# A change to a kernel

A Trainium2 kernel in Tile. Each change is traced through the code before it is run; then its result is given, and at the end why.

## The inputs

From the reference program:

~~~python
D_MODEL = 1024
BATCH = 1
SEQ = 256
DEPTH = 1
HEAD_DIM = 64
N_SWA_HEADS = 8
N_SWA_KV = 2
WINDOW = 128
BLOCK = 128
N_DSA_HEADS = 4
N_IDX_HEADS = 4
IDX_DIM = 64
TOPK_MAX = 256
N_MEM_HEADS = 4
MEM_LEN = 256
N_BRANCH = 3
D_FF = 4 * D_MODEL
ROPE_THETA = 10000.0
EPS = 1e-6
SWA_WIDTH = N_SWA_HEADS * HEAD_DIM
SWA_KV_WIDTH = N_SWA_KV * HEAD_DIM
DSA_WIDTH = N_DSA_HEADS * HEAD_DIM
MEM_WIDTH = N_MEM_HEADS * HEAD_DIM
IN_SPLITS = (SWA_WIDTH, SWA_KV_WIDTH, SWA_KV_WIDTH,
             DSA_WIDTH, HEAD_DIM, HEAD_DIM,
             N_IDX_HEADS * IDX_DIM, IDX_DIM, N_IDX_HEADS,
             MEM_WIDTH, N_BRANCH * D_MODEL)
D_IN = sum(IN_SPLITS)
DEPTH_2 = 2
N_A_LAYERS = DEPTH_2 // 2
N_B_LAYERS = DEPTH_2 - N_A_LAYERS
DN_ALPHA = (2.0 * DEPTH_2) ** 0.25
DN_BETA = (8.0 * DEPTH_2) ** -0.25
LN_EPS = 1e-5
FFN_DIM = int(math.ceil(8 * D_MODEL / 3 / 256)) * 256
SGU_HIDDEN = 4 * D_MODEL
SGU_HALF = SGU_HIDDEN // 2
SGU_GROUPS = 8
SGU_CHUNK = 128
N_HEADS = 16
def setup_inputs(seed=0):
    out = dict(first_inputs(seed))
    for name, value in second_inputs(seed + 1).items():
        if name != "x":
            out[name + "_2"] = value
    return out
def setup_inputs(seed=0):
    import zlib
    import numpy as np
    out = dict(_drawn_inputs(seed))
    spreads = {}
    factors = {'g_mix': 3.291,
     'b_gate': 8.0,
     'sinks': 23.624,
     'g_mem': 8.0,
     'g_mlp': 3.131,
     'g_final': 2.758,
     'rel_table_2': 4.062,
     'sgu_ln_g_2': 8.0,
     'sgu_ln_b_2': 51.02,
     'sgu_b_s_2': 4.737,
     'cmp_b1_2': 22.891}
    for name, (base, spread) in spreads.items():
        noise = np.random.default_rng([zlib.crc32(name.encode()), seed]).standard_normal(out[name].shape)
        drawn = base * np.exp(spread * noise) if base else spread * noise
        out[name] = jnp.asarray(drawn.astype(out[name].dtype))
    for name, factor in factors.items():
        out[name] = (out[name] * factor).astype(out[name].dtype)
    return out
~~~

## The kernel

This version passes the check below. Parts that the changes do not touch are left out, as marked.

~~~python
import math
from contextlib import ExitStack
import numpy as np
import concourse.bass as bass
import concourse.tile as tile
from concourse import mybir
import concourse._compat as _compat
def _quiet(msg, *args, **kwargs):
    pass
_compat.warn_once_per_call_stack = _quiet
_compat.log.warn_once_per_call_stack = _quiet
try:
# ... lines 13 to 19 left out
OP = mybir.AluOpType
AX = mybir.AxisListType
S = 256
D = 1024
KT = 8
EPS = 1e-6
LN_EPS = 1e-5
ALPHA = float(np.float32(4.0 ** 0.25))
BIG = 1e30
REPL = -3e38
# ... lines 30 to 41 left out
def flat(t):
    return t.rearrange("p a b -> p (a b)")
# ... lines 44 to 47 left out
    cols, parts, n = {}, [], 0
# ... lines 49 to 65 left out
        cols[name] = (n, n + a.shape[1])
# ... lines 67 to 127 left out
    def get(self, w, r0, nk, c0, c1, pump=True):
        if self.dry:
            ap = w[r0:r0 + nk * 128, c0:c1].rearrange("(k p) n -> p k n", p=128)
            self.specs.append((ap, nk, c1 - c0))
            return [(Null(), Null()), (Null(), Null())]
        self.i += 1
        if pump or self.np < self.i:
            self.pump()
        return self.t.pop(self.i - 1)
class Ker:
    def __init__(self, tc, nc, I, C, ccols, out, specs):
        self.tc, self.nc, self.I, self.C, self.cc, self.out, self.specs = tc, nc, I, C, ccols, out, specs
        self.dry = specs is None
    def pool(self, name, bufs=1, **k):
        return Null() if self.dry else self.tc.tile_pool(name=name, bufs=bufs, **k)
# ... lines 143 to 160 left out
    def bank(self, tag="u"):
        return self.ps.tile([128, 512], F32, name=tag, tag=tag)
    def big(self, shape, dt=F32):
        return self.bp.tile(shape, dt, name="big", tag="big")
    def med(self, shape, dt=F32):
        return self.mp.tile(shape, dt, name="med", tag="med")
    def t2(self, shape, dt=F32):
        return self.tp.tile(shape, dt, name="t2", tag="t2")
    def small(self, n=1, name="s"):
        return self.sm.tile([128, n], F32, name=f"{name}{n}", tag=f"{name}{n}")
# ... lines 171 to 177 left out
    def cst(self, n):
        return self.c[n]
    def col(self, n, k):
        g, r = self.vec[n]
        return self.vt[g][:, r + k:r + k + 1]
# ... lines 183 to 187 left out
    def vectors(self, names, q):
        nc, I = self.nc, self.I
        v = self.med([128, 128])
        r = 0
        g = len(self.vt)
        for n in names:
            ap = I[n]
            ap = ap.rearrange({1: "a -> a", 2: "a b -> (a b)", 3: "a b c -> (a b c)"}[len(ap.shape)])
            m = ap.shape[0] // 128
            q.dma_start(v[r:r + m], ap.rearrange("(r p) -> r p", p=128))
            self.vec[n] = (g, r)
            r += m
        t = self.cp.tile([128, r], F32, name=f"vt{g}")
        self.vt.append(t)
        def put():
            ps = self.bank()
            nc.tensor.transpose(ps[:, :r], v[:r], self.ident[:r, :r])
            nc.scalar.copy(t, ps[:, :r])
        return put
    def mm3(self, out, lh, ll, rh, rl, start, stop, **k):
        mm = self.nc.tensor.matmul
        mm(out, lh, rh, start=start, stop=False, **k)
# ... lines 210 to 221 stand in the diff
        nk = KT // len(ws)
        for wh, wl in ws:
            for i in range(nk):
                self.mm3(out, xh[:, k, ts], xl[:, k, ts], wh[:, i], wl[:, i], k == 0, k == KT - 1)
                k += 1
    def down(self, w, hh, hl, acc, t, first, last):
        ts = slice(t * 128, (t + 1) * 128)
        mm = self.nc.tensor.matmul
        for k, (wh, wl) in enumerate(w):
            st, en = first and k == 0, last and k == 1
            for a, b, s, e in ((hh, wh, st, False), (hh, wl, False, False), (hl, wh, False, en)):
                for n in range(2):
# ... lines 234 to 240 stand in the diff
                    self.mm3(acc[t][n][:, c0:c1], hh[:, k, ts], hl[:, k, ts], wh[:, 0, ns], wl[:, 0, ns], False,
                             i == 1 and k == 1, skip_group_check=c0 > 0)
# ... lines 243 to 249 stand in the diff
            nc.vector.tensor_scalar(y.bitcast(I32), nh.bitcast(I32), -0.5, 519526879.0, op0=OP.mult, op1=OP.add)
# ... lines 251 to 258 stand in the diff
        mvs = [self.stats(x, D, part, pin) for x in xs]
        nhs = [self.small(name="nh") for _ in xs]
        for mv, nh in zip(mvs, nhs):
            nc.vector.tensor_scalar(nh, mv[:, 0:1], mv[:, 0:1], mv[:, 1:2], op0=OP.mult, op1=OP.add)
        for nh in nhs:
            nc.vector.tensor_scalar(nh, nh, -0.5, -0.5 * EPS, op0=OP.mult, op1=OP.add)
        for x, n, y in zip(xs, ns, self.rsqrt(nhs)):
            for h in range(2):
                hs = slice(h * 512, (h + 1) * 512)
                nc.vector.tensor_scalar(n[:, hs], x[:, hs], y, None, op0=OP.mult)
    def stats(self, x, width, part=None, pin=False):
        nc = self.nc
        cuts = [0, 512, 768, 1024] if width == D else list(range(0, width + 1, 512))
        m = len(cuts) - 1
        st, mv = self.small(m * 6, "bst"), self.small(2, "bmv")
        for i, (c0, c1) in enumerate(zip(cuts, cuts[1:])):
            if part:
                part(c0, c1)
            b = nc.vector.bn_stats(st[:, 6 * i:6 * i + 6], x[:, c0:c1])
            if pin and i == 0:
                self.pin(b)
        nc.vector.bn_aggr(mv, st)
        return mv
    def ln_rows(self, x, width, part=None):
        nc = self.nc
        mv, nh = self.stats(x, width, part), self.small(name="nh")
        nc.vector.tensor_scalar(nh, mv[:, 1:2], -0.5, -0.5 * LN_EPS, op0=OP.mult, op1=OP.add)
        y, = self.rsqrt([nh])
        for c in range(0, width, 512):
            nc.vector.tensor_scalar(x[:, c:c + 512], x[:, c:c + 512], mv[:, 0:1], y, op0=OP.subtract, op1=OP.mult)
    def norm_T(self, n, t, g, b, x, act=False):
        nc = self.nc
        xh, xl = x
        ts = slice(t * 128, (t + 1) * 128)
        y = self.med([128, KT, 128])
        for h in range(4):
# ... lines 295 to 298 left out
            for j in range(2):
# ... lines 300 to 306 left out
                elif sc:
                    nc.scalar.activation(y[:, k], p, AF.Identity, scale=g(k), bias=b(k))
                else:
                    nc.vector.tensor_scalar(y[:, k], p, g(k), b(k), op0=OP.mult, op1=OP.add)
        for h in range(4):
# ... lines 312 to 318 stand in the diff
        self.first(B, 0)
        if nxt:
            next(nxt)
        self.first(A, 1)
        if nxt:
            next(nxt)
        end = self.first(B, 1)
        if not nxt:
# ... lines 327 to 337 stand in the diff
            return f(t)
        with self.tc.high_priority(100):
            return f(t)
    def accs(self):
        return [[self.bank("acc") for _ in range(2)] for _ in range(2)]
    def ff(self, x, ups, act, wd, acc, hooks={}):
        nc, W = self.nc, self.W
        xh, xl = x
        n = wd.shape[0] // 256
        m = 2 // len(ups)
        c1 = 256 * m
        def dn(c, pump=True):
            return W.get(wd, c * 256, 2, 0, D, pump)
        nk = KT // m
        ws = [W.get(ups[0], 0, nk, 0, c1)]
# ... lines 353 to 359 left out
        rows = []
        for t in range(2):
            ps = self.bank()
            for u in range(len(ups)):
                self.row(pcs[u * np_:(u + 1) * np_], xh, xl, ps[:, u * c1:(u + 1) * c1], t)
            rows.append(ps)
            yield
# ... lines 367 to 388 stand in the diff
            q.append((h, l))
            if c in hooks:
                hooks[c]()
# ... lines 392 to 396 left out
        ws = [dn(n - 2), dn(n - 1)]
# ... lines 398 to 417 left out
    def hl(self):
        return (self.t2([128, 2, S], F32R), self.t2([128, 2, S], F32R))
# ... lines 420 to 430 left out
        c1 = 6.28125
# ... lines 432 to 446 left out
    def rope(self, P, c0, nh, out, tmp, o0=0, paired=False):
# ... lines 448 to 466 left out
    def pair_T(self, src, dst, scale=1.0):
        ps = self.bank()
# ... lines 469 to 471 left out
    def heads(self, H, nk, score, mask, init, nm, den, vop):
        nc = self.nc
        nb = nk // 128
        G = min(H, 8 // nb)
        po = self.bank("acc")
        for h0 in range(0, H, G):
# ... lines 478 to 503 left out
            for h in range(h0, h0 + G):
                for b in range(nb):
                    nc.tensor.matmul(po[:, h * 64:(h + 1) * 64], PT[:, (h - h0) * nb + b], vop(h, b),
                                     start=b == 0, stop=b == nb - 1)
# ... lines 508 to 538 stand in the diff
            if i % 3 == 0:
                nc.vector.tensor_copy(PT[:, :n], pt[:, :n])
            else:
                nc.scalar.copy(PT[:, :n], pt[:, :n])
# ... lines 543 to 553 stand in the diff
        for i in range(n + 3):
            if i < n:
                front(i)
# ... lines 557 to 561 left out
        for _ in side:
            pass
    def scale_heads(self, out, po, f, H):
        v = lambda a: a.rearrange("p (h d) -> p h d", d=64)
        self.nc.vector.tensor_mul(v(out), v(po), f[:, :, None].to_broadcast([128, H, 64]))
    def rows_T(self, rows, t, nt, oh, ol, step=1, tag="acc"):
        nc = self.nc
        ts = slice(t * 128, (t + 1) * 128)
        for j0 in range(0, nt, 4):
            m = min(4, nt - j0)
            ps = self.bank(tag)
            for j in range(m):
                nc.tensor.transpose(ps[:, j * 128:(j + 1) * 128], rows[:, (j0 + j) * 128:(j0 + j + 1) * 128], self.ident)
            v = ps.rearrange("p (j s) -> p j s", s=128)[:, :m, ::step]
            o = oh[:, j0:j0 + m, ts]
            nc.scalar.copy(o, v)
            nc.vector.tensor_sub(ol[:, j0:j0 + m, ts], v, o.bitcast(F32))
    def proj_out(self, wd, h, acc, hooks={}):
        W = self.W
        n = wd.shape[0] // 256
        dn = lambda c: W.get(wd, c * 256, 2, 0, D)
        hs = [h(0), h(1)]
# ... lines 584 to 589 left out
        ws = [dn(n - 2), dn(n - 1)]
# ... lines 591 to 595 left out
    def blocks(self):
        nc, I = self.nc, self.I
        with ExitStack() as es:
            p = es.enter_context(self.pool("b1"))
            self.tp = es.enter_context(self.pool("t2", 7))
# ... lines 601 to 632 stand in the diff
        for h in range(2):
            hs = slice(h * 512, (h + 1) * 512)
# ... lines 635 to 667 stand in the diff
                       acc, hooks)
    def chain(self, R, merge):
        I = self.I
        acc = self.accs()
# ... lines 672 to 687 stand in the diff
        if self.dump("ah0", lambda t: X[:, t]):
            return
        s, X, x, acc = step(s, self.ln_bound(X, acc, 0, 1, 1.0), lambda x, acc: self.ffn(x, 0, 1, acc))
        if self.dump("ah1", lambda t: X[:, t]):
            return
        s, X, x, acc = step(s, self.ln_bound(X, acc, 0, 2, 0.5), lambda x, acc: self.kv_ffn(x, acc))
        if self.dump("ah2", lambda t: X[:, t]):
            return
        s, X, x, acc = step(s, self.ln_bound(X, acc, 1, 0, 0.5), lambda x, acc: self.nsa(x, acc))
        if self.dump("ah3", lambda t: X[:, t]):
            return
        s, X, x, acc = step(s, self.ln_bound(X, acc, 1, 1, 1.0), lambda x, acc: self.ffn(x, 1, 1, acc))
# ... lines 700 to 703 left out
        nc, I, W = self.nc, self.I, self.W
        w_in = I["sgu_w_in_2"][0]
        H = 2048
# ... lines 707 to 714 left out
        ws = W.get(w_in, 0, 4, H, H + 512)
        yield
        ws = ws + W.get(w_in, 512, 4, H, H + 512, False)
# ... lines 718 to 722 left out
        ws = self.med([128, 8, 128])
# ... lines 724 to 765 left out
    def toeplitz(self):
        nc, I = self.nc, self.I
# ... lines 768 to 771 left out
        ps = self.bank()
# ... lines 773 to 779 left out
        for i in range(2):
            tp = self.big([128, 8, 256])
            if not self.dry:
                src = bass.AP(tensor=scr.tensor, offset=scr.offset + i * 8 * 384, ap=[[1, 128], [384, 8], [1, 256]])
                nc.scalar.dma_start(tp, src)
            out.append(tp)
        return out
# ... lines 787 to 799 stand in the diff
        yield
        ws = ws + W.get(kvw, 512, 4, 0, 512, False)
        for t in range(2):
            row(ws, 0, t)
            yield
        W.pump()
        for j in range(1, 3):
# ... lines 807 to 817 stand in the diff
                for g in range(2):
                    for t in range(2):
# ... lines 820 to 841 stand in the diff
                nc.scalar.copy(T[:64, gs], ps[:64])
                nc.vector.tensor_copy(T[64:, gs, :S - 1], ps[64:, :, 1:])
            heads_T(slot, put)
            flt = self.med([128, 16, 4, 15])
            if self.dry:
                src = Null()
            else:
                t0 = T[:]
                src = bass.AP(tensor=t0.tensor, offset=t0.offset, ap=[list(t0.ap[0]), [2, 16], [S, 4], [16, 15]])
# ... lines 851 to 853 left out
        def compress():
# ... lines 855 to 890 left out
            for g in range(4):
                for f in range(2):
                    nc.tensor.matmul(ps[:, g * 64:(g + 1) * 64], hr[:, f, g].rearrange("p a b -> p (a b)"),
                                     self.w2[:, 1, f], start=f == 0, stop=f == 1)
# ... lines 895 to 901 stand in the diff
    def nsa(self, x, acc):
        nc, I, W = self.nc, self.I, self.W
        wq = I["nsa_w_qg_2"][0]
        qT = self.big([128, KT, S])
        tp = self.toeplitz()
        ws = W.get(wq, 0, 4, 0, 512)
        yield
        ws = ws + W.get(wq, 512, 4, 0, 512, False)
        rows = []
        for t in range(2):
            ps = self.bank()
            self.row(ws, *x, ps, t)
            r = self.t2([128, 512], F32)
            nc.scalar.copy(r, ps)
# ... lines 916 to 921 stand in the diff
        ws = W.get(wq, 0, KT, 1024, 1072)
        gn = self.p2.tile([48, 2, 128], F32, name="gn")
        ga = self.p2.tile([128, 2, 48], F32, name="ga")
        ps = self.bank()
# ... lines 926 to 929 left out
        ps = self.bank()
# ... lines 931 to 934 left out
        for c in range(2):
            ps = self.bank()
            for f in range(2):
                for t in range(2):
# ... lines 939 to 951 stand in the diff
        for t in range(2):
            nc.vector.memset(ec[t], 0.0)
        def compressed(t):
            nn = 15 if t else 7
            c0 = 31 if t else 159
            e = ec[t][:, :, :nn]
            ps = self.bank()
# ... lines 959 to 964 stand in the diff
                nc.vector.tensor_add(e[:, 8 * i:8 * i + 8], v[:, 8 * i:8 * i + 8, :nn],
                                     tp[i][:, :, c0:c0 + 16 * (nn - 1) + 1:16])
            nm, den = self.small(16, "nmc"), self.small(16, "denc")
# ... lines 968 to 983 left out
            for i in range(2):
                po = self.bank()
                for g in range(2):
                    nc.tensor.matmul(po[:, g * S:(g + 1) * S], pc[:, 2 * i + g], flat(self.vc[:, 2 * i + g]),
                                     start=True, stop=True)
# ... lines 989 to 1027 stand in the diff
        nc, I, W = self.nc, self.I, self.W
        w_in, wm = I["w_in"][0], I["w_mem_kv"][0]
        sl = lambda t: slice(t * 128, (t + 1) * 128)
        R = self.big([128, 2, D])
# ... lines 1032 to 1034 left out
        self.load_cst(names, self.cp.tile([128, 257], F32, name="cst"))
        self.ident = self.cst("ident")
        put = [self.vectors(("g_mix", "g_mem"), nc.scalar)]
        nc.sync.dma_start(R[:, 1], I["x"][0, 128:])
        if not self.dry:
            for _ in range(4):
                W.load()
        self.load_cst(("swa", "causal", "inv"), p.tile([128, 800], F32, name="cstp"))
# ... lines 1043 to 1050 stand in the diff
        ps = [self.bank("acc") for _ in range(2)]
        def half(ws, j, t):
            for i in range(4):
                wh, wl = ws[i // 2]
# ... lines 1055 to 1106 left out
        hb = lambda h: slice(64 * (h % 2), 64 * (h % 2) + 64)
# ... lines 1108 to 1111 left out
        vd = p.tile([128, 2, 64], F32, name="vd")
# ... lines 1113 to 1124 left out
        kdT = p.tile([128, S], F32, name="kdT")
# ... lines 1126 to 1133 left out
        isc = p.tile([128, 384], F32, name="isc")
        madd = p.tile([128, 384], F32, name="madd")
        TK = [(0, 0, 128), (1, 128, 256)]
        for t, o, nk in TK:
# ... lines 1138 to 1149 left out
            nc.vector.tensor_sub(isc[:, os_], isc[:, os_], self.cst("causal")[:, os_])
        nm = [self.med([128, D]) for _ in range(2)]
# ... lines 1152 to 1165 left out
        mv = p.tile([128, 2, S], F32, name="mv")
        w = W.get(w_in, 0, KT, 1476, 1732)
        ps = self.bank()
        self.up(w, *x, ps)
        nc.scalar.activation(flat(qmT), ps, AF.Copy, scale=-0.125)
        w = W.get(wm, 0, KT, 0, 256)
        ps = self.bank()
# ... lines 1173 to 1177 left out
        for j in range(4):
            self.pair_T(lambda t: Rq[:, t, j * 128:(j + 1) * 128], qsT[:, j], -0.125)
        rowproj(wm, 256, 512, m, mv)
# ... lines 1181 to 1200 stand in the diff
        def attend(H, TKs, qk, vop, mask, init, oh, ol, sinks=None):
            for t, o, nk in TKs:
                nm, den = self.small(8, "nm"), self.small(8, "den")
                po = banks[cnt[0] % 2]
                cnt[0] += 1
                def done(t=t, nm=nm, den=den, po=po):
                    if sinks is not None:
                        e = self.small(8, "es")
                        nc.vector.tensor_add(e, nm, sinks)
                        nc.scalar.activation(e, e, AF.Exp)
                        nc.vector.tensor_add(den, den, e)
                    rc = self.small(8, "rc")
                    nc.vector.reciprocal(rc[:, :H], den[:, :H])
                    o_rows = self.t2([128, 512], F32)
# ... lines 1215 to 1236 stand in the diff
            fs = slice(2 * c, 2 * c + 2)
            for br, (wp, nk, k0) in enumerate((("w_proj_swa", 4, 0), ("w_proj_dsa", 2, 0), ("w_proj_mem", 2, 2))):
                h, l = oh[min(br, 1)], ol[min(br, 1)]
                g = flat(gate[br][:, fs])
# ... lines 1241 to 1263 left out
def program(nc, arrays, stop=None):
    aps = {}
    for name, a in arrays.items():
        aps[name] = nc.dram_tensor(f"in_{name}_dram", a.shape, mybir.dt.from_np(a.dtype), kind="ExternalInput").ap()
    out = nc.dram_tensor("out_0_dram", (1, S, D), F32, kind="ExternalOutput").ap()
    _, cols = consts()
    C = aps.pop("consts")
# ... lines 1271 to 1282 left out
~~~

## The check

Each version is built for the chip and then run in the instruction-level simulator with its race detector on. The run must end, and the outputs must be finite and agree with the reference within bounds. A version can fail by a data race, a semaphore race, a deadlock, NaN or inf, wrong values, a read of memory that it has not written, or a refusal by the build. The simulator fills memory that was never written with NaN and refuses most reads of bytes that still belong to an earlier tile. Tile gives a tile its slot at its first write; tiles of one tag take their slots in the order in which the code first writes them, while other ready work may be reordered; a deadlock over slots is found when the kernel is built.

## Change 1, to the kernel above

~~~diff
--- before.py
+++ after.py
@@ -210,12 +210,17 @@
         mm(out, lh, rl, start=False, stop=False, **k)
         mm(out, ll, rh, start=False, stop=stop, **k)
     def up(self, w, xh, xl, ps):
+        for _ in self.up_steps(w, xh, xl, ps):
+            pass
+    def up_steps(self, w, xh, xl, ps):
         for f in range(2):
             o = ps[:, f * S:(f + 1) * S]
             fs = slice(f * 128, (f + 1) * 128)
             for k in range(KT):
                 wh, wl = w[k // 4]
                 self.mm3(o, wh[:, k % 4, fs], wl[:, k % 4, fs], xh[:, k], xl[:, k], k == 0, k == KT - 1)
+                if k % 4 == 3:
+                    yield
     def row(self, ws, xh, xl, out, t):
         ts = slice(t * 128, (t + 1) * 128)
         k = 0
@@ -234,7 +239,7 @@
                     mm(acc[t][n], a[:, k, ts], b[:, 0, n * 512:(n + 1) * 512], start=s, stop=e)
     def down_last(self, ws, hs, acc, t):
         ts = slice(t * 128, (t + 1) * 128)
-        for n, c0, c1 in ((0, 0, 512), (1, 0, 256), (1, 256, 512)):
+        for n, c0, c1 in ((0, 0, 512), (1, 0, 512)):
             for i, (w, (hh, hl)) in enumerate(zip(ws, hs)):
                 for k, (wh, wl) in enumerate(w):
                     ns = slice(n * 512 + c0, n * 512 + c1)
@@ -243,7 +248,7 @@
     def split(self, h, l, x):
         self.nc.scalar.copy(h, x)
         return self.nc.vector.tensor_sub(l, x, h.bitcast(F32))
-    def rsqrt(self, nhs):
+    def rsqrt(self, nhs, side=iter(())):
         nc = self.nc
         ys = [(nh, self.small(name="nwy"), self.small(name="nwa")) for nh in nhs]
         for nh, y, a in ys:
@@ -251,8 +256,12 @@
         for _ in range(3):
             for nh, y, a in ys:
                 nc.vector.tensor_scalar(a, y, y, nh, op0=OP.mult, op1=OP.mult)
+            next(side, None)
             for nh, y, a in ys:
                 nc.vector.tensor_scalar(y, a, 1.5, y, op0=OP.add, op1=OP.mult)
+            next(side, None)
+        for _ in side:
+            pass
         return [y for nh, y, a in ys]
     def rms_rows(self, xs, ns, part=None, pin=False):
         nc = self.nc
@@ -312,7 +321,7 @@
             ks = slice(2 * h, 2 * h + 2)
             end = self.split(xh[:, ks, ts], xl[:, ks, ts], y[:, ks])
         return end
-    def weave(self, prev, A, B, C, nxt):
+    def weave(self, prev, A, B, nxt):
         next(prev)
         self.first(A, 0)
         next(prev)
@@ -327,11 +336,9 @@
             return
         next(nxt)
         if self.dry:
-            C()
             next(nxt)
         else:
             with self.tc.issue_after(end.ins):
-                C()
                 next(nxt)
     def first(self, f, t):
         if self.dry:
@@ -367,22 +374,20 @@
         W.pump()
         y = [act(ps[:, :c1], ps[:, c1:], 1) for ps in rows]
         q = []
+        for i in range(m):
+            h, l = self.hl()
+            ps = self.bank()
+            for f in range(2):
+                for t in range(2):
+                    o = f * S + t * 128
+                    nc.tensor.transpose(ps[:, o:o + 128], y[t][:, (2 * i + f) * 128:(2 * i + f + 1) * 128], self.ident)
+            self.split(flat(h), flat(l), ps)
+            q.append((h, l))
         for c in range(m, n):
             ws = [W.get(w, 0, KT, c * 256, (c + 1) * 256) for w in ups]
             pss = [self.bank() for _ in ups]
             for w, ps in zip(ws, pss):
                 self.up(w, xh, xl, ps)
-            if c == m:
-                for i in range(m):
-                    h, l = self.hl()
-                    ps = self.bank()
-                    for f in range(2):
-                        for t in range(2):
-                            o = f * S + t * 128
-                            nc.tensor.transpose(ps[:, o:o + 128], y[t][:, (2 * i + f) * 128:(2 * i + f + 1) * 128],
-                                                self.ident)
-                    self.split(flat(h), flat(l), ps)
-                    q.append((h, l))
             yv = act(pss[0], pss[-1], 0)
             h, l = self.hl()
             self.split(flat(h), flat(l), yv)
@@ -508,31 +513,35 @@
         return po
     def attention(self, units, score_bank, pts, side=iter(())):
         nc = self.nc
+        width = lambda u: sum(p[0] for p in u[1])
         groups = []
         for u in units:
-            nb = u[0] // 128
-            if groups and groups[-1][0][0] == u[0] and len(groups[-1]) * nb < 4:
+            if groups and groups[-1][0][1][0][0] == u[1][0][0] and sum(map(width, groups[-1])) + width(u) <= 512:
                 groups[-1].append(u)
             else:
                 groups.append([u])
         es, PTs = {}, {}
         def front(i):
             e = es[i] = self.t2([128, 512])
-            for j, (nk, score, mask, init, nm, den, v, out, done) in enumerate(groups[i]):
+            c = 0
+            for score, parts, done in groups[i]:
                 ps = score_bank()
-                score(ps[:, :nk])
-                ej = e[:, j * nk:(j + 1) * nk]
-                if mask is None:
-                    nc.vector.tensor_reduce(nm, ps[:, :nk], axis=AX.X, op=OP.min)
-                    src = ps[:, :nk]
-                else:
-                    nc.vector.tensor_tensor_reduce(ej, ps[:, :nk], mask, 1.0, init, op0=OP.add, op1=OP.min,
-                                                   accum_out=nm)
-                    src = ej
-                nc.scalar.activation(ej, src, AF.Exp, bias=nm, scale=-1.0, accum_out=den)
+                score(ps)
+                o = 0
+                for nk, mask, init, nm, den, v, out in parts:
+                    src = ps[:, o:o + nk]
+                    ej = e[:, c:c + nk]
+                    if mask is None:
+                        nc.vector.tensor_reduce(nm, src, axis=AX.X, op=OP.min)
+                    else:
+                        nc.vector.tensor_tensor_reduce(ej, src, mask, 1.0, init, op0=OP.add, op1=OP.min, accum_out=nm)
+                        src = ej
+                    nc.scalar.activation(ej, src, AF.Exp, bias=nm, scale=-1.0, accum_out=den)
+                    o += nk
+                    c += nk
         def middle(i):
             e, pt = es.pop(i), pts[i % 2]
-            n = len(groups[i]) * groups[i][0][0]
+            n = sum(map(width, groups[i]))
             for c in range(0, n, 128):
                 nc.tensor.transpose(pt[:, c:c + 128], e[:, c:c + 128], self.ident)
             PT = PTs[i] = self.t2([128, 512])
@@ -543,11 +552,12 @@
         def back(i):
             PT = PTs.pop(i)
             c = 0
-            for nk, score, mask, init, nm, den, v, out, done in groups[i]:
-                nb = nk // 128
-                for b in range(nb):
-                    nc.tensor.matmul(out, PT[:, c:c + 128], v(b), start=b == 0, stop=b == nb - 1)
-                    c += 128
+            for score, parts, done in groups[i]:
+                for nk, mask, init, nm, den, v, out in parts:
+                    nb = nk // 128
+                    for b in range(nb):
+                        nc.tensor.matmul(out, PT[:, c:c + 128], v(b), start=b == 0, stop=b == nb - 1)
+                        c += 128
                 if done:
                     done()
         n = len(groups)
@@ -601,32 +611,45 @@
             R, merge = self.mixers(p)
         es = ExitStack()
         with es:
-            self.tp = es.enter_context(self.pool("t2", 8))
-            self.gp = es.enter_context(self.pool("gp"))
+            self.tp = es.enter_context(self.pool("t2", 9))
             self.W.add(es.enter_context(self.pool("whi2")), es.enter_context(self.pool("wlo2")), 2)
             self.p2 = es.enter_context(self.pool("p2"))
             self.chain(R, merge)
-    def rms_bound(self, R, acc, g, name, last):
+    def rms_bound(self, R, acc, g, last):
         nc = self.nc
         X = self.big([128, 2, D])
-        n = {}
         xT = self.new_xT()
+        n = [X[:, t] if last else self.med([128, D]) for t in range(2)]
+        gB = self.bcast(self.I[g] if len(self.I[g].shape) == 2 else self.I[g][None, :], "gB")
         def A(t):
+            x = X[:, t]
             def part(c0, c1):
-                nc.vector.tensor_add(X[:, t, c0:c1], acc[t][c0 // 512][:, c0 % 512:(c1 - 1) % 512 + 1], R[:, t, c0:c1])
-            n[t] = self.med([128, D])
-            self.rms_rows([X[:, t]], [n[t]], part)
+                nc.vector.tensor_add(x[:, c0:c1], acc[t][c0 // 512][:, c0 % 512:(c1 - 1) % 512 + 1], R[:, t, c0:c1])
+            mv, nh = self.stats(x, D, part), self.small(name="nh")
+            nc.vector.tensor_scalar(nh, mv[:, 0:1], mv[:, 0:1], mv[:, 1:2], op0=OP.mult, op1=OP.add)
+            nc.vector.tensor_scalar(nh, nh, -0.5, -0.5 * EPS, op0=OP.mult, op1=OP.add)
+            y, = self.rsqrt([nh])
+            for cs in self.cuts:
+                nc.vector.scalar_tensor_tensor(n[t][:, cs], x[:, cs], y, gB[:, cs], op0=OP.mult, op1=OP.mult)
         def B(t):
-            return self.norm_T(n[t], t, lambda k: self.col(g, k), None, xT, t == 0)
-        def C():
-            if last:
-                for hs, gB in self.halves(self.I[g][None, :], "gB"):
-                    for t in range(2):
-                        nc.vector.scalar_tensor_tensor(X[:, t, hs], n[t][:, hs], ALPHA, gB, op0=OP.mult, op1=OP.mult)
-        return A, B, C, X, xT
+            return self.cols(n[t], t, xT)
+        return A, B, X, xT
+    cuts = [slice(c, c + 256) for c in range(0, D, 256)]
+    def cols(self, rows, t, x):
+        nc = self.nc
+        xh, xl = x
+        ts = slice(t * 128, (t + 1) * 128)
+        for h in range(4):
+            ps = self.bank()
+            for j in range(2):
+                k = 2 * h + j
+                nc.tensor.transpose(ps[:, j * 128:(j + 1) * 128], rows[:, k * 128:(k + 1) * 128], self.ident)
+            ks = slice(2 * h, 2 * h + 2)
+            end = self.split(xh[:, ks, ts], xl[:, ks, ts], ps[:, :256].rearrange("p (k s) -> p k s", k=2))
+        return end
     def bcast(self, row, name):
         n = row.shape[1]
-        t = self.med([128, n]) if n > 512 else self.gp.tile([128, n], F32, name=name)
+        t = self.med([128, n])
         self.nc.scalar.dma_start(t, row.to_broadcast([128, n]))
         return t
     def halves(self, row, name):
@@ -635,33 +658,32 @@
             yield hs, self.bcast(row[:, hs], name)
     def ln_bound(self, R, acc, layer, i, scale, last=False):
         nc, I = self.nc, self.I
-        g, b = I["ln_g_2"][layer, i:i + 1], I["ln_b_2"][layer, i:i + 1]
-        r = {}
-        X = None if last else self.big([128, 2, D])
+        X = self.big([128, 2, D])
         xT = None if last else self.new_xT()
-        o = (layer * 3 + i) * KT
-        if last:
-            gB, bB = self.bcast(g, "gB"), self.bcast(b, "bB")
+        gB, bB = (self.bcast(I[v][layer, i:i + 1], n) for v, n in (("ln_g_2", "gB"), ("ln_b_2", "bB")))
         def A(t):
-            r[t] = self.med([128, D])
+            x = X[:, t]
+            e = nc.gpsimd if last and t == 0 else nc.vector
+            ce = e if last else nc.gpsimd
             def part(c0, c1):
-                nc.vector.scalar_tensor_tensor(r[t][:, c0:c1], acc[t][c0 // 512][:, c0 % 512:(c1 - 1) % 512 + 1], scale,
-                                               R[:, t, c0:c1], op0=OP.mult, op1=OP.add)
-            self.ln_rows(r[t], D, part)
+                nc.vector.scalar_tensor_tensor(x[:, c0:c1], R[:, t, c0:c1], ALPHA / scale,
+                                               acc[t][c0 // 512][:, c0 % 512:(c1 - 1) % 512 + 1], op0=OP.mult, op1=OP.add)
+            def centre():
+                for cs in self.cuts:
+                    ce.scalar_tensor_tensor(x[:, cs], x[:, cs], mv[:, 0:1], gB[:, cs], op0=OP.subtract, op1=OP.mult)
+                    yield
+            mv, nh = self.stats(x, D, part), self.small(name="nh")
+            nc.vector.tensor_scalar(nh, mv[:, 1:2], -0.5, -0.5 * LN_EPS / scale ** 2, op0=OP.mult, op1=OP.add)
+            y, = self.rsqrt([nh], centre())
+            for j, cs in enumerate(self.cuts):
+                e.scalar_tensor_tensor(x[:, cs], x[:, cs], y, bB[:, cs], op0=OP.mult, op1=OP.add)
+                if last and j % 2:
+                    hs = slice(j * 256 - 256, j * 256 + 256)
+                    nc.sync.dma_start(self.out[0, t * 128:(t + 1) * 128, hs], x[:, hs])
         def B(t):
-            if last:
-                nc.vector.tensor_mul(r[t], r[t], gB)
-                nc.vector.tensor_add(r[t], r[t], bB)
-                nc.sync.dma_start(self.out[0, t * 128:(t + 1) * 128], r[t])
-                return
-            return self.norm_T(r[t], t, lambda k: self.col("ln_g_2", o + k), lambda k: self.col("ln_b_2", o + k), xT, t == 0)
-        def C():
-            for (hs, gB), (_, bB) in zip(self.halves(g, "gB"), self.halves(b, "bB")):
-                nc.vector.tensor_scalar(bB, bB, ALPHA, None, op0=OP.mult)
-                for t in range(2):
-                    nc.vector.scalar_tensor_tensor(X[:, t, hs], r[t][:, hs], ALPHA, gB, op0=OP.mult, op1=OP.mult)
-                    nc.vector.tensor_add(X[:, t, hs], X[:, t, hs], bB)
-        return A, B, C, X, xT
+            if not last:
+                return self.cols(X[:, t], t, xT)
+        return A, B, X, xT
     def ffn(self, x, layer, i, acc, hooks={}):
         I = self.I
         return self.ff(x, [I["ffn_w1_2"][layer, i], I["ffn_w3_2"][layer, i]], self.swiglu, I["ffn_w2_2"][layer, i],
@@ -672,16 +694,16 @@
         s = self.proj_out(I["w_out"][0], merge, acc)
         next(s)
         def step(s, bound, make):
-            A, B, C, X, x = bound
+            A, B, X, x = bound
             acc = self.accs() if make else None
             nxt = make(x, acc) if make else None
-            self.weave(s, A, B, C, nxt)
+            self.weave(s, A, B, nxt)
             return nxt, X, x, acc
-        s, X, x, acc = step(s, self.rms_bound(R, acc, "g_mlp", "x1", False), lambda x, acc: self.ff(
+        s, X, x, acc = step(s, self.rms_bound(R, acc, "g_mlp", False), lambda x, acc: self.ff(
             x, [I["w_mlp_in"][0]], self.relu2, I["w_mlp_out"][0], acc))
         if self.dump("x1", lambda t: X[:, t]):
             return
-        s, X, x, acc = step(s, self.rms_bound(X, acc, "g_final", "b1", True), lambda x, acc: self.ffn(x, 0, 0, acc))
+        s, X, x, acc = step(s, self.rms_bound(X, acc, "g_final", True), lambda x, acc: self.ffn(x, 0, 0, acc))
         if self.dump("ab1", lambda t: X[:, t]):
             return
         s, X, x, acc = step(s, self.ln_bound(X, acc, 0, 0, 0.5), lambda x, acc: self.sgu(x, acc))
@@ -787,13 +809,17 @@
     def kv_ffn(self, x, acc):
         nc, I, W = self.nc, self.I, self.W
         kvw = I["kv_w_2"]
-        self.kv = self.big([128, 2, 2, 512])
+        self.v = self.p2.tile([128, 2, 2, 256], F32, name="v")
+        ks = self.med([128, 2, 2, 256])
         kvc = self.med([128, 2, 512])
-        kvs = [kvc, self.kv[:, 0], self.kv[:, 1]]
         def row(ws, j, t):
             ps = self.bank()
             self.row(ws, *x, ps, t)
-            nc.scalar.copy(kvs[j][:, t], ps)
+            if j == 0:
+                nc.scalar.copy(kvc[:, t], ps)
+            else:
+                nc.scalar.copy(ks[:, j - 1, t], ps[:, :256])
+                nc.scalar.copy(self.v[:, j - 1, t], ps[:, 256:])
         def ld(j):
             return W.get(kvw, 0, 4, j * 512, (j + 1) * 512) + W.get(kvw, 512, 4, j * 512, (j + 1) * 512)
         ws = W.get(kvw, 0, 4, 0, 512)
@@ -807,11 +833,14 @@
             ws = ld(j)
             for t in range(2):
                 row(ws, j, t)
-        self.kT = self.big([128, 2, 4, S])
+        self.kh, self.kl = (self.big([128, 4, 2, S], F32R) for _ in range(2))
+        fl = []
+        pe = self.p2.tile([128, 2, 16], F32, name="pe")
         def heads_T(slot, put):
             d = self.med([128, 2, 4, 2, 64])
             for t in range(2):
-                src = kvs[slot // 2][:, t, slot % 2 * 256:(slot % 2 + 1) * 256].rearrange("p (g d) -> p g d", g=4)
+                src = kvc[:, t, slot * 256:(slot + 1) * 256] if slot < 2 else ks[:, slot // 2 - 1, t]
+                src = src.rearrange("p (g d) -> p g d", g=4)
                 nc.vector.tensor_copy(d[:, t], src[:, :, None, :].to_broadcast([128, 4, 2, 64]))
             for a in range(2):
                 ps = self.bank()
@@ -820,22 +849,25 @@
                         nc.tensor.transpose(ps[:, g * S + t * 128:g * S + (t + 1) * 128],
                                             d[:, t, 2 * a + g].rearrange("p a b -> p (a b)"), self.ident)
                 put(a, ps.rearrange("p (g s) -> p g s", g=2))
-        for slot in (2, 4):
-            heads_T(slot, lambda a, ps: nc.scalar.copy(self.kT[:, slot // 2 - 1, 2 * a:2 * a + 2], ps))
-        pe = self.p2.tile([128, 2, 16], F32, name="pe")
-        per = self.med([32, 128])
-        nc.scalar.dma_start(per, I["cmp_pe_2"].rearrange("s (j a) d -> (s j) (a d)", a=2))
-        ps = self.bank()
-        nc.tensor.transpose(ps[:, :32], per, self.ident[:32, :32])
-        nc.vector.tensor_copy(flat(pe), ps[:, :32])
-        self.w2 = self.p2.tile([128, 2, 2, 64], F32, name="w2")
-        self.w2d = self.p2.tile([128, 2, 2, 64], F32, name="w2d")
-        for s in range(2):
-            nc.scalar.dma_start(self.w2[:, s], I["cmp_w2_2"][s].rearrange("(f p) d -> p f d", p=128))
-        for i in range(2):
-            nc.scalar.dma_start(self.w2d[:, :, i], I["cmp_w2_2"][0].rearrange("(f p) d -> p f d", p=128))
-        fl = [self.big([128, 2, 16, 60], F32R) for _ in range(2)]
-        for slot in range(2):
+        def keys():
+            for slot in (2, 4):
+                def put(a, ps):
+                    o = (slice(None), slice(2 * a, 2 * a + 2), slot // 2 - 1)
+                    self.split(self.kh[o], self.kl[o], ps)
+                heads_T(slot, put)
+                per = self.med([32, 128])
+            nc.scalar.dma_start(per, I["cmp_pe_2"].rearrange("s (j a) d -> (s j) (a d)", a=2))
+            ps = self.bank()
+            nc.tensor.transpose(ps[:, :32], per, self.ident[:32, :32])
+            nc.vector.tensor_copy(flat(pe), ps[:, :32])
+            self.w2 = self.p2.tile([128, 2, 2, 64], F32, name="w2")
+            self.w2d = self.p2.tile([128, 2, 2, 64], F32, name="w2d")
+            for s in range(2):
+                nc.scalar.dma_start(self.w2[:, s], I["cmp_w2_2"][s].rearrange("(f p) d -> p f d", p=128))
+            for i in range(2):
+                nc.scalar.dma_start(self.w2d[:, :, i], I["cmp_w2_2"][0].rearrange("(f p) d -> p f d", p=128))
+            fl.extend(self.big([128, 2, 16, 60], F32R) for _ in range(2))
+        def windows(slot):
             T = self.med([128, 4, S])
             def put(a, ps):
                 gs = slice(2 * a, 2 * a + 2)
@@ -895,7 +927,7 @@
             for r in range(4):
                 rs = slice(32 * r, 32 * r + 32)
                 nc.vector.tensor_copy(self.vc[rs, :, r], ps[rs, :256].rearrange("p (g d) -> p g d", g=4))
-        f = self.ffn(x, 1, 0, acc, {2: compress})
+        f = self.ffn(x, 1, 0, acc, {1: keys, 2: lambda: windows(0), 3: lambda: windows(1), 4: compress})
         for _ in range(3):
             next(f)
         yield from f
@@ -916,6 +948,15 @@
             rows.append(r)
             yield
         W.pump()
+        hb = lambda h: slice(64 * (h % 2), 64 * (h % 2) + 64)
+        qs = {}
+        def stack(t, g):
+            if (t, g) not in qs:
+                Q = qs[t, g] = self.t2([128, 4, 128], F32R)
+                for e in range(2):
+                    a, q = hb(e), qT[hb(e), 2 * g:2 * g + 2, t * 128:(t + 1) * 128]
+                    nc.scalar.copy(Q[a, 2 * e:2 * e + 2], q)
+                    nc.gpsimd.tensor_sub(Q[hb(1 - e), 2 * e:2 * e + 2], q, Q[a, 2 * e:2 * e + 2].bitcast(F32))
         def put(f, ps):
             nc.scalar.activation(flat(qT[:, f:f + 2]).rearrange("p (a s) -> p a s", s=128),
                                  ps.rearrange("p (a s) -> p a s", s=128)[:, :, ::-1], AF.Copy, scale=-0.125)
@@ -939,13 +980,11 @@
                     o = f * S + t * 128
                     nc.tensor.transpose(ps[:, o:o + 128], rows[t][:, (2 * c + f) * 128:(2 * c + f + 1) * 128], self.ident)
             put(2 * c, ps)
-        for c in range(2, 4):
-            ws = W.get(wq, 0, KT, c * 256, (c + 1) * 256)
-            ps = self.bank()
-            self.up(ws, *x, ps)
-            put(2 * c, ps)
+        ws = W.get(wq, 0, KT, 512, 768)
+        ps = self.bank()
+        self.up(ws, *x, ps)
+        put(4, ps)
         oh, ol = self.big([128, KT, S], F32R), self.big([128, KT, S], F32R)
-        hb = lambda h: slice(64 * (h % 2), 64 * (h % 2) + 64)
         gt = [ga[:, t].rearrange("p (h b) -> p h b", b=3) for t in range(2)]
         co = [self.med([128, D]) for _ in range(2)]
         ec = [self.p2.tile([128, 16, 32], F32, name=f"ec{t}") for t in range(2)]
@@ -959,6 +998,8 @@
             for j in range(8):
                 nc.tensor.matmul(ps[:, j * 32:(j + 1) * 32], qT[:, j, t * 128:(t + 1) * 128], flat(self.kcB[:, j // 2]),
                                  start=True, stop=True)
+                if j == 3:
+                    yield
             yield
             v = ps[:, :256].rearrange("p (h n) -> p h n", n=16)
             for i in range(2):
@@ -989,39 +1030,54 @@
                 self.scale_heads(co[t][:, i * 512:(i + 1) * 512], po, den[:, 8 * i:8 * i + 8], 8)
                 yield
         def side():
-            for _ in zip(compressed(0), compressed(1)):
+            ws = W.get(wq, 0, KT, 768, 1024)
+            ps = self.bank()
+            for _ in self.up_steps(ws, *x, ps):
                 yield
+            put(6, ps)
+            stack(0, 2)
+            for t in range(2):
+                for _ in compressed(t):
+                    yield
         units = []
-        for t in range(2):
-            ts = slice(t * 128, (t + 1) * 128)
+        orows = [self.med([128, D]) for _ in range(2)]
+        order = [(t, g) for g0 in (0, 2) for t in range(2) for g in (g0, g0 + 1)]
+        for (t, g), nxt in zip(order, order[1:] + [None]):
             nk = (t + 1) * 128
-            orow = self.med([128, D])
-            for b in range(2):
-                for i in range(2):
-                    nm, den = self.small(8, "nm"), self.small(8, "den")
-                    po = acc[i][0]
-                    def done(t=t, b=b, i=i, den=den, po=po, orow=orow):
-                        rc = self.small(8, "rc")
-                        nc.vector.reciprocal(rc, den)
-                        nc.vector.tensor_mul(rc, rc, gt[t][:, 8 * i:8 * i + 8, 1 + b])
-                        os_ = orow[:, i * 512:(i + 1) * 512]
-                        if b == 0:
-                            self.scale_heads(os_, po, rc, 8)
-                        else:
-                            tmp = self.t2([128, 512], F32)
-                            nc.vector.tensor_add(os_, os_, co[t][:, i * 512:(i + 1) * 512])
-                            self.scale_heads(tmp, po, rc, 8)
-                            nc.vector.tensor_add(os_, os_, tmp)
-                        if b and i:
-                            self.rows_T(orow, t, KT, oh, ol, -1, "u")
-                    for h in range(8):
-                        hh = 8 * i + h
-                        units.append((
-                            nk, lambda o, hh=hh, b=b, ts=ts, nk=nk: nc.tensor.matmul(
-                                o, qT[hb(hh), hh // 2, ts], self.kT[hb(hh), b, hh // 4, :nk], start=True, stop=True),
-                            tp[i][:, h, 256 - nk:], BIG, nm[:, h:h + 1], den[:, h:h + 1],
-                            lambda kb, hh=hh, b=b: self.kv[:, b, kb, 256 + (hh // 4) * 64:320 + (hh // 4) * 64],
-                            po[:, h * 64:(h + 1) * 64], done if h == 7 else None))
+            orow = orows[t]
+            nm, den = self.small(8, "nm"), self.small(8, "den")
+            po = acc[g % 2][0]
+            def done(t=t, g=g, den=den, po=po, orow=orow):
+                rc = self.small(8, "rc")
+                nc.vector.reciprocal(rc, den)
+                v = rc.rearrange("p (h b) -> p h b", b=2)
+                nc.vector.tensor_mul(v, v, gt[t][:, 4 * g:4 * g + 4, 1:])
+                tmp = self.t2([128, 512], F32)
+                self.scale_heads(tmp, po, rc, 8)
+                v = tmp.rearrange("p (h b d) -> p h b d", b=2, d=64)
+                os_ = orow[:, g * 256:(g + 1) * 256]
+                nc.vector.tensor_add(os_.rearrange("p (h d) -> p h d", d=64), v[:, :, 0], v[:, :, 1])
+                if g > 1:
+                    hs = slice((g - 2) * 512, (g - 1) * 512)
+                    nc.vector.tensor_add(orow[:, hs], orow[:, hs], co[t][:, hs])
+                if g == 3:
+                    self.rows_T(orow, t, KT, oh, ol, -1, "u")
+            for h in range(4):
+                def score(ps, t=t, g=g, h=h, nk=nk, nxt=nxt):
+                    if h == 0:
+                        stack(t, g)
+                    if h == 2 and nxt and nxt != (0, 2):
+                        stack(*nxt)
+                    a, j = hb(h), 2 * (h % 2) + h // 2
+                    Q = qs[t, g]
+                    o = ps[:, :2 * nk].rearrange("p (b s) -> p b s", b=2)
+                    nc.tensor.matmul(o, Q[:, j], self.kh[:, g, :, :nk], start=True, stop=False)
+                    nc.tensor.matmul(o, Q[a, j], self.kl[a, g, :, :nk], start=False, stop=True)
+                parts = [(nk, tp[g // 2][:, 4 * (g % 2) + h, 256 - nk:], BIG, nm[:, 2 * h + b:2 * h + b + 1],
+                          den[:, 2 * h + b:2 * h + b + 1],
+                          lambda kb, g=g, b=b: self.v[:, b, kb, g * 64:(g + 1) * 64],
+                          po[:, (2 * h + b) * 64:(2 * h + b + 1) * 64]) for b in range(2)]
+                units.append((score, parts, done if h == 3 else None))
         self.attention(units, self.bank, (acc[0][1], acc[1][1]), side())
         yield from self.proj_out(I["nsa_w_o_2"][0], lambda c: (oh[:, 2 * c:2 * c + 2], ol[:, 2 * c:2 * c + 2]), acc)
     def mixers(self, p):
@@ -1043,8 +1099,7 @@
         pos = p.tile([128, 2], I32, name="pos")
         nc.scalar.dma_start(pos, I["positions"].rearrange("o (t p) -> p (o t)", p=128))
         nr = [self.med([128, D]) for _ in range(2)]
-        put += [self.vectors(("b_gate", "cmp_b1_2"), nc.sync),
-                self.vectors(("ln_g_2", "ln_b_2", "g_mlp", "g_final"), nc.sync)]
+        put.append(self.vectors(("b_gate", "cmp_b1_2"), nc.sync))
         x = self.new_xT()
         gm = lambda k: self.col("g_mix", k)
         PI = self.med([128, 2, 452])
@@ -1181,20 +1236,25 @@
         qdT = p.tile([128, 2, S], F32, name="qdT")
         for j in range(2):
             self.pair_T(lambda t: Rd[:, t, j * 128:(j + 1) * 128], qdT[:, j], -0.125)
-        for r in range(8):
+        def topk():
+            for r in range(8):
+                for t, o, nk in TK:
+                    os_ = slice(o, o + nk)
+                    m8 = self.small(8, "m")
+                    nc.vector.max(m8, isc[:, os_])
+                    nc.vector.match_replace(isc[:, os_], m8, isc[:, os_], REPL)
+                yield
+            yield
             for t, o, nk in TK:
                 os_ = slice(o, o + nk)
-                m8 = self.small(8, "m")
-                nc.vector.max(m8, isc[:, os_])
-                nc.vector.match_replace(isc[:, os_], m8, isc[:, os_], REPL)
-        for t, o, nk in TK:
-            os_ = slice(o, o + nk)
-            nc.vector.tensor_scalar(madd[:, os_], isc[:, os_], -2e38, BIG, op0=OP.is_gt, op1=OP.mult)
-            nc.vector.tensor_add(madd[:, os_], madd[:, os_], self.cst("causal")[:, os_])
+                nc.vector.tensor_scalar(madd[:, os_], isc[:, os_], -2e38, BIG, op0=OP.is_gt, op1=OP.mult)
+                nc.vector.tensor_add(madd[:, os_], madd[:, os_], self.cst("causal")[:, os_])
+        tk = topk()
         def side():
             for j in range(16):
                 if j * 10 // 16 > (j - 1) * 10 // 16 or j == 0:
                     gates(1)
+                next(tk, None)
                 yield
         banks = [self.bank("acc") for _ in range(4)]
         units, outs, cnt = [], [], [0]
@@ -1215,22 +1275,22 @@
                     self.scale_heads(o_rows[:, :H * 64], po[:, :H * 64], rc[:, :H], H)
                     self.rows_T(o_rows, t, H // 2, oh, ol, 1, "u")
                 for h in range(H):
-                    def score(out, h=h, t=t, nk=nk):
+                    def score(ps, h=h, t=t, nk=nk):
                         q, k = qk(h, t)
-                        nc.tensor.matmul(out, q, k[:, :nk], start=True, stop=True)
-                    units.append((nk, score, None if mask is None else mask[:, o:o + nk], init(h), nm[:, h:h + 1],
-                                  den[:, h:h + 1], lambda b, h=h: vop(h, b), po[:, h * 64:(h + 1) * 64],
-                                  done if h == H - 1 else None))
+                        nc.tensor.matmul(ps[:, :nk], q, k[:, :nk], start=True, stop=True)
+                    part = (nk, None if mask is None else mask[:, o:o + nk], init(h), nm[:, h:h + 1], den[:, h:h + 1],
+                            lambda b, h=h: vop(h, b), po[:, h * 64:(h + 1) * 64])
+                    units.append((score, [part], done if h == H - 1 else None))
         oh, ol = [self.med([128, 4, S], F32R) for _ in range(2)], [self.med([128, 4, S], F32R) for _ in range(2)]
         attend(8, TK, lambda h, t: (qsT[64 * (h // 4):64 * (h // 4) + 64, h % 4, sl(t)],
                                     ksT[64 * (h // 4):64 * (h // 4) + 64]),
                lambda h, b: vs[:, b, 64 * (h // 4):64 * (h // 4) + 64],
                self.cst("swa"), lambda h: nsink[:, h:h + 1], oh[0], ol[0], sink)
-        attend(4, TK, lambda h, t: (qdT[hb(h), h // 2, sl(t)], kdT[hb(h)]),
-               lambda h, b: vd[:, b], madd, lambda h: BIG, oh[1][:, 0:2], ol[1][:, 0:2])
         attend(4, [(0, 0, 256), (1, 0, 256)],
                lambda h, t: (qmT[hb(h), h // 2, sl(t)], mkT[hb(h), h // 2]),
                lambda h, b: mv[:, b, h * 64:(h + 1) * 64], None, lambda h: None, oh[1][:, 2:4], ol[1][:, 2:4])
+        attend(4, TK, lambda h, t: (qdT[hb(h), h // 2, sl(t)], kdT[hb(h)]),
+               lambda h, b: vd[:, b], madd, lambda h: BIG, oh[1][:, 0:2], ol[1][:, 0:2])
         self.attention(units, self.bank, banks[2:], side())
         def merge(c):
             y = None
~~~

### Trace

1. Hunks in order.
- `up` becomes `up_steps`, which yields after k=3 and k=7. `down_last` writes acc n=1 in one 512-column piece.
- `rsqrt` takes `side`. `weave` loses `C`.
- `ff` moves its row transposes ahead of the loop (t2, tag "u").
- `attention` units become (score, parts, done), grouped by width up to 512.
- Pool t2 goes from 8 to 9 and pool gp goes. Both bounds are rewritten with gB/bB in med and X in big.
- `kv_ffn`: `self.v` in p2, `ks` in med, `kh`/`kl` in big, and the work moves into hooks 1 to 4.
- `nsa`: `stack` tiles in t2, new unit order, last q chunk inside `side`.
- `mixers`: top-k inside `side`, memory heads before DSA heads.

2. `down_last`: does a group lose its start? Every `mm3` there has `start=False`; acc was opened earlier by `down`. Stop comes at i=1, k=1 with `skip_group_check` false, once per bank. The output is 512 fp32, one bank. Closed.

3. `up_steps`: f=0 covers columns 0:256 for k=0..7, then f=1 opens columns 256:512 with a start. That start clears bits for the whole bank (the Trainium skill, PSUM page), but f=0 has already finished. Across the yields other matmuls use other tiles. Closed.

4. Scaling in the bounds: the old R carried ALPHA and r = scale·acc + R. The new x = (ALPHA/scale)·R + acc is that value over scale, with epsilon `LN_EPS / scale ** 2`. The normalised value is equal. X is now stored unscaled, and the second `rms_bound` no longer multiplies by ALPHA. The first `rms_bound` stores plain R+acc as before. Consistent.

5. `centre()` versus `rsqrt`: three rounds give six `next` calls, and a final drain follows. Four slices of 256 yield four times. All slices hold (x−mean)·gB before `* y + bB`. `mv` is bound before the generator starts. `stats` reads x before `centre` alters it, on tracked tiles. When `last`, stores at j=1 and j=3 cover 0:512 and 512:1024. GpSimd operands are all SBUF, since PSUM is touched only in `part` on Vector.

6. `kv_ffn`: who writes kh, kl, w2 and fl before use? The ffn loop starts at c=1, so hook 1 (`keys`) runs, then windows 2 and 3, then compress at 4; n = 2816/256 = 11. `fl.extend` precedes `windows(0)`. `per` is allocated in both trips of the slot loop; the first tile is never written and so takes no slot. `kh[:, 2a:2a+2, b]` is [128,2,256], matching the put view. Values: `ps[:, 256:]` go to `v[:, j-1, t]`, the old columns 256 and up.

7. `stack` indices: head h of group g lives at qT index 2g+h//2, half hb(h). For e=h%2, Q[hb(e), 2e:2e+2] takes the rounded part and the other half takes the residue; j = 2(h%2)+h//2 gives h=0→0, 1→2, 2→1, 3→3. Both halves of kh hold the same key because `d` is doubled. So the first matmul gives (qh+ql)·kh and the second qh·kl on 64 rows. Output columns 2·nk are 256 or 512. The two matmuls are in program order into one bank, start then stop.

8. Is the GpSimd subtraction legal with output on the other 64 partitions? Both inputs start at the same partition and all operands are in SBUF. The Trainium skill says each Pool core works on its own 16 partitions for ordinary compute; it does not say whether the output may start elsewhere. A residual risk remains.

9. `attention` in `nsa`: t=0 units are width 256, two per group; t=1 units fill a group. Order (0,0),(0,1),(1,0),(1,1),(0,2),(0,3),(1,2),(1,3) gives 2+2+4+4+2+2+4+4 = 24 groups. The middle/back/side calls are left out; `range(n + 3)` fits back(i-3), with side advanced once per trip as the working assumption.
 - Qs: `stack(0,2)` in side needs qT 4:6, written by `put(4)` before attention. (0,3) needs qT 6:8, from `put(6)` at side step 5; its stack comes at group 13. Closed.
 - `compressed(0)` reads all of qT, after `put(6)`.

10. Is `co` written before `done` reads it? (0,2) ends in group 13, back at i=16. (1,2) ends in group 19, back at i=22. Side spends 4 steps on matmuls, then compressed(0), then compressed(1). Printed yields of each compressed are 4 plus h hidden ones; co[1]'s first half arrives near step 4+(4+h)+(3+h), which is 17 for h=3 and 21 for h=5. It fits unless many yields are hidden. co[0] is comfortably early.

11. `done` algebra: column 2h+b in rc, den and po. `gt[..., 1:]` gives two branches. The quarter sums fill orow 256g onward; g=2 adds co 0:512 and g=3 adds 512:1024, each after both its quarters exist. `rows_T` runs at g=3.

12. t2 slots in `nsa`: with middle(i-2), the live tiles at middle are e_i, e_{i-1}, e_{i-2}, two PT, so 5; add Q current, next and (0,2), so 8. In `done`, e_{i-2} is gone and tmp arrives, so 8 again. Nine slots leave one for the hidden part of `compressed`. No cycle is visible.

13. Big: in `nsa` R, kh, kl, qT, two tp, oh and ol make 8, the old count with kv and kT. At A(0) X replaces released tiles. Med gains early gB and bB, while its bufs are left out. Space: gp frees about 4 KiB, v adds 4, t2 adds 2, vt frees about 0.4; the total cannot be formed.

14. Top-k in `mixers`: groups are 2 (swa t0) + 4 (swa t1) + 4 (memory), so DSA's first is group 10. `topk` yields at calls 1 to 8, again at 9, and call 10 writes `madd`. With one side call at the end of each trip, call 10 is at i=9, before front(10) reads `madd`. Exact, and it closes under that assumption.

15. PSUM: acc takes 4 banks, "u" the other 4. Side holds one, front uses up to two in turn. po banks acc[g%2][0] are reused after `done` reads them, tracked by tile dependencies.

16. Weighing: no certain fault appears. The riskiest new accesses are `madd` under DSA, closed by the tenth `next(tk, None)` before front(10), and the partition-crossing GpSimd subtraction. Med slots and total space stay open but show no cycle. The forecast is a pass, with build refusal or slot deadlock as the main alternatives.

Verdict before the run: it passes the check (chance of passing: 75 in 100).

### Result

The version was refused by the build.

~~~text
ValueError: I-5762: Engine Pool is invalid for TensorScalarPtr instruction. Must be DVE. A scalar_tensor_tensor runs only on the Vector engine (DVE), and the compiler refuses the program. Use nc.vector.scalar_tensor_tensor
  line 347, in first: return f(t)
  line 677, in A: y, = self.rsqrt([nh], centre())
  line 259, in rsqrt: next(side, None)
  line 673, in centre: ce.scalar_tensor_tensor(x[:, cs], x[:, cs], mv[:, 0:1], gB[:, cs], op0=OP.subtract, op1=OP.mult)
~~~

## Trying a fix

The message says that a `scalar_tensor_tensor` was issued on Pool, where only the Vector engine takes it. The traceback runs from `A` through `self.rsqrt([nh], centre())` to the first `next(side, None)`, which starts `centre()`. There `ce` is `nc.gpsimd`, because the change wrote `ce = e if last else nc.gpsimd`. Step 5 checked only that the Pool operands lie in SBUF, which does not make the instruction exist on Pool. The same slip stands in `e = nc.gpsimd if last and t == 0 else nc.vector`: in the last bound, t=0 would send both the centring and the `bB` pass to Pool. A repair has to issue both calls on Vector for every bound. Doing so keeps the fused form, the `side` interleaving, the new scaling and the split stores.

~~~diff
--- before.py
+++ after.py
@@ -664,6 +664,4 @@
         def A(t):
             x = X[:, t]
-            e = nc.gpsimd if last and t == 0 else nc.vector
-            ce = e if last else nc.gpsimd
             def part(c0, c1):
                 nc.vector.scalar_tensor_tensor(x[:, c0:c1], R[:, t, c0:c1], ALPHA / scale,
@@ -671,5 +669,5 @@
             def centre():
                 for cs in self.cuts:
-                    ce.scalar_tensor_tensor(x[:, cs], x[:, cs], mv[:, 0:1], gB[:, cs], op0=OP.subtract, op1=OP.mult)
+                    nc.vector.scalar_tensor_tensor(x[:, cs], x[:, cs], mv[:, 0:1], gB[:, cs], op0=OP.subtract, op1=OP.mult)
                     yield
             mv, nh = self.stats(x, D, part), self.small(name="nh")
@@ -677,5 +675,5 @@
             y, = self.rsqrt([nh], centre())
             for j, cs in enumerate(self.cuts):
-                e.scalar_tensor_tensor(x[:, cs], x[:, cs], y, bB[:, cs], op0=OP.mult, op1=OP.add)
+                nc.vector.scalar_tensor_tensor(x[:, cs], x[:, cs], y, bB[:, cs], op0=OP.mult, op1=OP.add)
                 if last and j % 2:
                     hs = slice(j * 256 - 256, j * 256 + 256)
~~~

Both calls now name `nc.vector`, the engine the message asks for, and `part` and `rms_bound` already use the same instruction there. The operands and order stay the same, so no value changes, and no tile or slot is added. The risk is what the early refusal hid: med slots with `gB` and `bB`, the nine t2 slots, the space total, and the Pool subtraction in `stack` with its output on other partitions. These weigh more than the patch itself. Chance of passing: 66 in 100.

The patched version passed the check.

The run confirms that the refusal is gone and that no second fault stood behind it in the check; the patched version was not run on a chip. The patch cures the fault for the check and gives up the Pool share of the centring and of the last bound. "A repair has to issue both calls on Vector" is too strong: unfused steps built like the `nc.gpsimd.tensor_sub` in `stack`, which Pool accepts, might stay on Pool.

## Why change 1 failed

The deciding rule, that a `scalar_tensor_tensor` belongs to the Vector engine alone, comes from the build's message. Before the change the removed lines of `ln_bound` kept it by naming `nc.vector` outright, so the engine did not depend on `last` or `t`. The refusal comes while the instruction is emitted, before any scheduling or data enters, so no slot, wait or value takes part.

On a chip. The build refuses this version, so no program exists and nothing reaches a chip.

The trace in hindsight. Step 5 went wrong. It says "GpSimd operands are all SBUF, since PSUM is touched only in `part` on Vector". That sentence is true, but it settles only where the operands live; the step did not ask whether Pool has a `scalar_tensor_tensor` at all. Step 1 had already reduced this hunk to "both bounds are rewritten" and dropped the engine change. The printed code shows it: the removed lines call `nc.vector.scalar_tensor_tensor`, while the added ones route the call through `ce`, which is `nc.gpsimd` in each of the five `ln_bound` calls that are printed.

Step 8 examined the other new Pool instruction, `nc.gpsimd.tensor_sub` in `stack`, and left it as a residual risk. The cores are counted from the start partition of the operand, so an output that starts 64 partitions away from the inputs stays in the same core's share. The patched version keeps that line and passes the check. Step 16 says "no certain fault appears", which is false, since every printed `ln_bound` call is refused. It ranked the subtraction and `madd` as riskiest, and named build refusal only as a general alternative.

To carry over. When a change moves an instruction to another engine, in particular through a variable such as `ce`, resolve the variable for each case and check that this engine accepts that instruction, separately from whether it can reach the operands' memory.
